# A change to a kernel

A Trainium2 kernel in raw Bass. Each change is traced through the code before it is run; then its result is given, and at the end why.

## The inputs

From the reference program:

~~~python
D_MODEL = 2048
BATCH = 1
SEQ = 256
DEPTH = 2
N_EVEN = (DEPTH + 1) // 2
N_ODD = DEPTH // 2
HEAD_DIM = 128
FOX_HEADS = (D_MODEL // 2) // HEAD_DIM
RET_HEADS = (D_MODEL // 2) // HEAD_DIM
FOX_WIDTH = FOX_HEADS * HEAD_DIM
RET_WIDTH = RET_HEADS * HEAD_DIM
Q_BLOCK = 128
RET_CHUNK = 128
S5_WIDTH = D_MODEL // 2
S5_GROUP = 16
S5_GROUPS = S5_WIDTH // S5_GROUP
S5_STATE = 64
CONV_WIDTH = D_MODEL // 2
CONV_K = 3
MEM_LEN = 256
XA_HEADS = 4
XA_HEAD_DIM = 128
XA_WIDTH = XA_HEADS * XA_HEAD_DIM
D_FF = 4 * D_MODEL
EVEN_IN = 3 * FOX_WIDTH + FOX_HEADS + 4 * RET_WIDTH
ODD_IN = S5_WIDTH + 3 * CONV_WIDTH
MIX_OUT = FOX_WIDTH + RET_WIDTH
EPS = 1e-6
ROPE_BASE = 10000.0
kernel_name = 'hybrid_fox_retnet_s5_shortconv_trunk'
F32 = jnp.float32
~~~

The reference program's inputs, by name, type and shape:

~~~text
x: float32 [1, 256, 2048]
mem: float32 [1, 256, 2048]
norm_mix: float32 [2, 2048]
norm_xattn: float32 [2, 2048]
norm_mlp: float32 [2, 2048]
norm_mem: float32 [2048]
norm_final: float32 [2048]
ab_w_in: float32 [1, 2048, 7176]
ab_b_forget: float32 [1, 8]
ab_w_out: float32 [1, 2048, 2048]
cd_w_in: float32 [1, 2048, 4096]
s5_a_re: float32 [1, 64, 64]
s5_a_im: float32 [1, 64, 64]
s5_b_re: float32 [1, 64, 64, 16]
s5_b_im: float32 [1, 64, 64, 16]
s5_c_re: float32 [1, 64, 16, 64]
s5_c_im: float32 [1, 64, 16, 64]
s5_d: float32 [1, 64, 16]
s5_log_step: float32 [1, 64, 64]
s5_w_glu: float32 [1, 1024, 1024]
conv_w: float32 [1, 3, 1024]
cd_w_out: float32 [1, 2048, 2048]
xa_wq: float32 [2, 2048, 512]
xa_wkv: float32 [2, 2048, 1024]
xa_wo: float32 [2, 512, 2048]
mlp_w1: float32 [2, 2048, 8192]
mlp_w2: float32 [2, 8192, 2048]
~~~

## The kernel

This version passes the check below. Parts that the changes do not touch are left out, as marked.

~~~python
from contextlib import ExitStack
import concourse.bass as bass
import numpy as np
from concourse import mybir
F32 = mybir.dt.float32
F32R = mybir.dt.float32r
BF16 = mybir.dt.bfloat16
I32 = mybir.dt.int32
ACT = mybir.ActivationFunctionType
ALU = mybir.AluOpType
AX = mybir.AxisListType
P = 128
# ... lines 13 to 15 left out
NB = 512
BLOCKS = D // NB
FF = 4 * D
# ... lines 19 to 22 left out
CHUNK = 1024
CHUNKS = FF // CHUNK
G, GC, ST = 64, 16, 64
Q = G // 2
T8 = 8
J = L // T8
GW = T8 * GC
# ... lines 30 to 34 left out
    def at(self, what, plus=0, by=1):
# ... lines 36 to 39 left out
    def bump(self, what, k=1):
        self.n[what] = self.n.get(what, 0) + k
        return self.at(what)
# ... lines 43 to 50 left out
def plan(kind, order=(0, 1, 2, 3), kbase=0):
# ... lines 52 to 66 left out
def trunk(nc, x, mem, norm_mix, norm_xattn, norm_mlp, norm_mem, norm_final, ab_w_in, ab_b_forget,
# ... lines 68 to 71 left out
    with ctx:
        def sb(name, shape, dt=F32):
            return ctx.enter_context(nc.sbuf_tensor(name, shape, dt))
        def sem(name):
            return ctx.enter_context(nc.semaphore(name))
# ... lines 77 to 83 left out
        ident = sb("ident", [P, P])
# ... lines 85 to 99 left out
        def view(at, n, pattern=None, p=P, **sizes):
            assert at + n <= A_SIZE
            a = arena[0:p, at:at + n]
            return a.rearrange(pattern, **sizes) if pattern else a
# ... lines 104 to 108 left out
        s5b = view(4480, 1024, "p (r q c) -> p r q c", r=2, q=Q)
        s5c = view(5504, 1024, "p (r q c) -> p r q c", r=2, q=Q)
        pw = view(6528, 576, "p (r k q) -> p r k q", r=2, k=9)
        pb = view(7104, 512, "p (r k q) -> p r k q", r=2, k=8)
# ... lines 113 to 115 left out
        etab = view(1024, 1024, "p (b q r w) -> p b q r w", b=2, q=2, r=2)
        vtmp = view(2048, 288)
        gtmp = view(2336, 288)
        vtmp2 = view(2624, 288)
        gtmp2 = view(4192, 288)
# ... lines 121 to 128 stand in the diff
        hid = view(0, 1024, "p (b n) -> p b n", b=4)
        rot = view(1024, 1024, "p (t n) -> p t n", t=TOK)
        rtmp = view(2048, 1024, "p (a t h n) -> p a t h n", a=2, t=TOK, h=4)
# ... lines 132 to 139 left out
        fbias = [view(at_, 4 * 384, "p (h n) -> p h n", h=4) for at_ in (1024, 6144)]
# ... lines 141 to 152 left out
        CB = J // T8
# ... lines 154 to 167 left out
        rc = [view(at_, 512) for at_ in (4160, 4672)]
        a8x = view(10432, 512, "p (r k q) -> p r k q", r=2, k=T8)
# ... lines 170 to 172 left out
        a8 = sb("a8", [P, 2, T8, Q])
        onat = view(9408, 1024, "p (t n) -> p t n", t=TOK)
        yy = view(6336, 2048, "p (t n) -> p t n", t=TOK)
        sg = view(4096, 2048, "p (t n) -> p t n", t=TOK)
        gfin = view(6144, 2048)
        fin = view(2048, 4096, "p (t n) -> p t n", t=TOK)
# ... lines 179 to 184 stand in the diff
        uc_d = nc.dram_tensor("uc_d", [G, L, GC], F32, kind="Internal").ap()
        kv_d = nc.dram_tensor("kv_d", [2, P, 1024], F32, kind="Internal").ap()
        t_d = nc.dram_tensor("t_d", [P, G, GW], F32, kind="Internal").ap()
        c_d = nc.dram_tensor("c_d", [8, L], F32, kind="Internal").ap()
        y_d = nc.dram_tensor("y_d", [2, L, Q * GC], F32, kind="Internal").ap()
# ... lines 190 to 198 left out
        at_full = sem("at_full")
        at_free = [sem(f"at_free{b}") for b in range(2)]
# ... lines 201 to 208 left out
        cst = {n: sem(f"ld_{n}") for n in ("id", "cst", "grow", "mrow", "mem", "x", "s5", "ff", "tri", "skip", "gf")}
# ... lines 210 to 221 left out
        t_out = sem("t_out")
        s5_par, s5_sin, s5_lam, s5_inv, s5_pw = (sem(n) for n in (
            "s5_par", "s5_sin", "s5_lam", "s5_inv", "s5_pw"))
# ... lines 225 to 231 stand in the diff
        u_out = sem("u_out")
        uc_in, et_in = ([sem(f"{n}{b}") for b in range(3)] for n in ("uc_in", "et_in"))
        ca_in = [sem(f"ca_in{b}") for b in range(4)]
# ... lines 235 to 243 left out
        par_of = {n: i for i, n in enumerate((
            "lre", "lim", "ls", "step", "k", "r", "e", "mag", "th", "ph", "sin", "cos",
# ... lines 246 to 248 left out
        FW = 1024
        E_COL = {"fq": 0, "fk": FW, "fv": 2 * FW, "rq": 3 * FW + 8, "rk": 4 * FW + 8,
                 "rv": 5 * FW + 8, "rg": 6 * FW + 8}
# ... lines 252 to 267 stand in the diff
        OB = 4 + 14 + 4 + 2 + 4 + 8 * CHUNKS - 1
        block = ctx.enter_context(nc.Block())
        def wait_freed(eng, p, back):
# ... lines 271 to 278 left out
        def table_parts(coef, power, q0, n):
            shape = [P, 2, n, GC]
            cr, ci = (coef[:, r, q0:q0 + 2, :].unsqueeze(2).to_broadcast(shape) for r in range(2))
# ... lines 282 to 287 stand in the diff
            return t[:, i // 2, 2 * (i % 2):2 * (i % 2) + 2]
        def split_weights(t, kind, i):
            v = t[:, i % RING]
            return v.rearrange("p a n -> p (a n)").rearrange("p (k n) -> p k n", k=8) if kind in ("heads", "query") else v
# ... lines 292 to 294 left out
        def _(sp):
            p = Place()
            p.n = {"half": 0, "unit": 0}
            def slab(i, src, first=False):
                if not first:
                    sp.wait_ge(lo_ready, p.at("half", 2 * i + 2 - 8))
                sp.dma_start(raw[:, i], src.rearrange("(k p) n -> p k n", p=P)).then_inc(raw_landed[i], 16)
            def load(kind, w, cols, order=(0, 1, 2, 3), row0=0, first=False, hook=None):
                for i in range(RING):
                    if kind == "query":
                        sp.wait_ge(lo_ready, p.at("half", 2 * i + 2 - 8))
                        for e, (hh, kh) in enumerate(Q_ORDER[2 * i:2 * i + 2]):
                            sp.dma_start(half_weights(raw, kind, 2 * i + e),
                                         w[kh * 1024:(kh + 1) * 1024, hh * P:(hh + 1) * P]
                                         .rearrange("(k p) n -> p k n", p=P)).then_inc(raw_landed[i], 16)
                        continue
                    if kind == "heads":
                        if not first:
                            sp.wait_ge(lo_ready, p.at("half", 2 * i + 2 - 8))
                        sp.dma_start(raw[:, i].rearrange("p a (b n) -> p (a b) n", b=2),
                                     w[(i // 2) * 1024:(i // 2 + 1) * 1024,
# ... lines 316 to 321 stand in the diff
                            sp.wait_ge(lo_ready, p.at("half", 2 * i + 2 - 8))
                        for b in range(2):
                            sp.dma_start(raw[:, i, 2 * b:2 * b + 2], w[i * 256:(i + 1) * 256, b * NB:(b + 1) * NB]
                                         .rearrange("(k p) n -> p k n", p=P)).then_inc(raw_landed[i], 16)
                        continue
                    if kind in ("full", "wide"):
                        c, r = cols[0], order[i] * NB
                    elif kind == "pair":
                        c, r = cols[i % 2], (i // 2) * NB
                    elif kind == "seq":
                        c, r = cols[i // 2], (i % 2) * NB
                    else:
                        c, r = cols[i], 0
                    rows = slice(row0 + r, row0 + r + NB) if isinstance(row0, int) else bass.ds(row0 + r, NB)
                    cc = slice(c, c + NB) if isinstance(c, int) else bass.ds(c, NB)
                    slab(i, w[rows, cc], first)
                    if hook:
# ... lines 339 to 359 stand in the diff
            sp.dma_start(ident[:, :], eye).then_inc(cst["id"], 16)
            for e in range(2):
                sp.dma_start(memt[:, :, e * L:(e + 1) * L], mem[0].rearrange("(t p) n -> p t n", p=P)[
                    :, :, e * L:(e + 1) * L]).then_inc(mem_in[0] if e else mem_first, 16)
                sp.dma_start(raw[:, 0, 2 * e:2 * e + 2], xa_wkv[0][e * L:(e + 1) * L, 0:NB]
                             .rearrange("(k p) n -> p k n", p=P)).then_inc(raw_landed[0] if e else raw_first, 16)
            def small_loads():
                for r0, src in ((MIX, norm_mix), (XAT, norm_xattn), (MLP, norm_mlp)):
                    sp.dma_start(grow[r0:r0 + 32, :], src.rearrange("l (k p) -> (l k) p", p=P))\
                        .then_inc(cst["grow"], 16)
                sp.dma_start(crow[0:24, :], conv_w[0].rearrange("s (k p) -> (s k) p", p=P)).then_inc(cst["grow"], 16)
# ... lines 371 to 377 left out
            for dst, src in ((mask[:, :], causal), (cs[:, :, :, :], rope.rearrange("p (a t n) -> p a t n", a=2, t=TOK)),
                             (bfor[:, :], ab_b_forget[0:1, :].to_broadcast([P, 8]))):
                sp.dma_start(dst, src).then_inc(cst["cst"], 16)
# ... lines 381 to 384 left out
            for n in range(2):
                load("full", xa_wkv[1], [n * NB])
            for name, g in E_UNITS:
                load("full", ab_w_in[0], [E_COL[name] + g * NB])
            for n in range(BLOCKS):
                load("full", ab_w_out[0], [n * NB], order=OUT_ORDER)
            load("query", xa_wq[0], [0])
            load("mixed", xa_wo[0], [n * NB for n in range(4)])
            mlp(0, TAB_CHUNKS)
            def s5_loads(s):
                ks = [k for k in (s - X8_T - 6, s - X8_T - 5) if 0 <= k < 8]
# ... lines 396 to 402 stand in the diff
                        P * k:P * (k + 1)]).then_inc(uc_in[k % 3], 16)
                for k in ks:
                    if k >= 3:
                        sp.wait_ge(at_full, at_before_x + k - 2)
                    sp.dma_start(ETb[k % 3], et_d[:, 4 * k:4 * k + 4]).then_inc(et_in[k % 3], 16)
                for k in (s - Y_T - 4, s - Y_T - 3):
                    if 0 <= k < 16:
                        b = k % 4
                        if k == 0:
                            sp.wait_ge(t_out, 16 * T8)
                            for c in range(2):
                                sp.wait_ge(ca_out[c], 16 * 8)
                            sp.wait_ge(ca_zero, 2)
                        sp.wait_ge(at_full, at_before_y + max(k - 3, 0))
                        for g in range(2):
                            ln = slice(64 * g, 64 * g + 64)
# ... lines 419 to 424 left out
            for o in range(2):
                load("pair", cd_w_out[0], [2 * o * NB, (2 * o + 1) * NB], row0=1024,
                     hook=lambda i, o=o: s5_loads(8 * (8 + o) + 2 * i))
            load("seq", s5_w_glu[0], [0, NB])
            load("pair", cd_w_out[0], [0, NB])
            sp.wait_ge(at_full, at_before_y + 16)
            sp.wait_ge(kv_out, 32)
            sp.dma_start(kvk[:, :, :], kv_d[0].rearrange("p (h n) -> p h n", h=4)).then_inc(kv_in, 16)
            sp.dma_start(kvv[:, :, :], kv_d[1].rearrange("p (t n) -> p t n", t=TOK)).then_inc(kv_in, 16)
# ... lines 434 to 437 left out
            for t in range(TOK):
                sp.wait_ge(fin_ready, t + 1)
                sp.dma_start(out[0][t * P:(t + 1) * P, D // 2:D], fin[:, t, D // 2:D]).then_inc(out_done, 16)
            sp.wait_ge(out_done, 16 * BLOCKS)
        @block.tensor
        def _(pe):
# ... lines 444 to 551 left out
            def open_at():
                n = p.n.setdefault("at", 0)
                if n >= 2:
                    pe.wait_ge(at_free[n % 2], n // 2)
                return at[:, n % 2, :]
            def close_at(last):
                last.then_inc(at_full, 1)
                p.bump("at")
# ... lines 560 to 579 left out
            def s5_rows():
                pe.wait_ge(cst["s5"], 16 * 15)
                bank = open_at()
                close_at(pe.transpose(bank[:, 0:96], s5row[0:96, :], ident[0:96, 0:96]))
                for r in range(2):
                    bank = open_at()
# ... lines 586 to 601 stand in the diff
                        ln = 2 * GC * (2 * r + q)
                        last = mm(bank[ln:ln + 2 * GC, 0:GW], eb[:, b, q, r, :], cz[b][:, q, r, 0:GW])
                close_at(last)
            def s5_params(t):
                if t == ROWS_T:
# ... lines 607 to 615 stand in the diff
                    if i == 5:
                        pe.wait_ge(x_in[u], 16)
                        transpose_block(h[:, :, u * NB:(u + 1) * NB], x_tok, 4 * u)
# ... lines 619 to 636 left out
            def forget_turn():
                n = p.n["at"] - 1
                pe.wait_ge(at_free[n % 2], n // 2 + 1)
# ... lines 640 to 655 left out
            def ret_out(g, hh):
                b = hh % 2
                pe.wait_ge(at_free[decayed[hh][0]], decayed[hh][1])
# ... lines 659 to 835 left out
            def wide_unit(tok, after):
                n0, par_ = p.n["at"], p.n["block"] % 2
                banks = [at[:, (n0 + d) % 2, :] for d in range(2)] + [acc[:, 2 * par_ + d, :] for d in range(2)]
                for i in range(HALVES):
# ... lines 840 to 844 left out
                    for hh, o in enumerate(banks):
                        if i == 0 and hh < 2:
                            pe.wait_ge(at_free[(n0 + hh) % 2], (n0 + hh) // 2)
# ... lines 848 to 856 left out
                        if i == 7 and hh < 3:
                            last.then_inc(at_full if hh < 2 else wide_done, 1)
# ... lines 859 to 892 left out
            def mlp(final, params=None, tables=None):
                apart = TAB_CHUNKS if tables else ()
                trips = CHUNKS - 2 - len(apart)
                def step(first, last, beside=None, t0=0):
                    def u_after(u):
                        def after(i):
                            if first and u == 0:
                                after_pairs(i)
                            if beside:
                                beside(t0 + 8 * u + i)
                        return after
                    if first:
                        wide_unit(x_tok, u_after(0))
                    else:
                        hidden_unit(x_tok, u_after(0))
                    hidden_unit(x_tok, u_after(1))
                    for j in range(4):
                        y_tok[2 * j] = (hid_ready, p.at("hid", j + 1))
                    p.bump("hid", 4)
                    unit("pair", yt, y_tok, u_after(2))
                    def last_after(i):
                        if i == 0:
                            h_block(0, 2)
                        if i == 2:
                            h_block(1, 1)
                    if last and final:
                        final_pair(y_tok)
                    else:
                        unit("pair", yt, y_tok, last_after if last else u_after(3))
# ... lines 922 to 940 left out
            def s5_x(k):
# ... lines 942 to 947 left out
                for q in range(4):
                    for r in range(2):
                        for s in range(2):
                            ln = slice(64 * s, 64 * s + 64)
# ... lines 952 to 1013 left out
        def _(act):
# ... lines 1015 to 1018 left out
            def link(ins):
                steps[0] += 1
                ins.then_inc(act_step, 1)
                act.wait_ge(act_step, steps[0])
# ... lines 1023 to 1062 left out
            def copy_tp(dsts):
                for dst, w in dsts:
                    act.wait_ge(tp_full, p.at("tp", 1))
                    act.activation(dst, tp[:, p.n["tp"] % 2, 0:w], ACT.Copy).then_inc(tp_free[p.n["tp"] % 2], 1)
# ... lines 1067 to 1083 left out
            def at_copy(copies):
                n = p.n["at"]
                act.wait_ge(at_full, n + 1)
                for dst, src in copies(at[:, n % 2, :]):
                    last = act.activation(dst, src, ACT.Copy)
                last.then_inc(at_free[n % 2], 1)
                p.bump("at")
            act.dma_start(mrow[0:16, :], norm_mem.rearrange("(k p) -> k p", p=P)).then_inc(cst["mrow"], 16)
            act.wait_ge(tp_full, 1)
            act.activation(gain[:, MEM:MEM + 16], tp[:, 0, 0:16], ACT.Copy).then_inc(tp_free[0], 1)
# ... lines 1094 to 1096 left out
            def s5_params(t):
                if t == ROWS_T + 3:
                    at_copy(lambda bank: [(par[:, 0:3, :].rearrange("p k q -> p (k q)"), bank[:, 0:96])])
                    for r in range(2):
                        at_copy(lambda bank: [(s5c[:, r].rearrange("p q c -> p (q c)"), bank)])
                if t == SIN_T:
                    act.wait_ge(s5_par, 1)
# ... lines 1104 to 1123 stand in the diff
                for q in range(2):
                    act.dma_start(k_d.rearrange("c (s k q) w -> k q s c w", s=2, q=2)[k, q],
                                  ksb[2 * GC * q:2 * GC * (q + 1), :]).then_inc(k_out, 16)
# ... lines 1127 to 1165 left out
            def softmax_exp(causal, scale=None, row=None):
# ... lines 1167 to 1173 left out
                last.then_inc(*((sm_exp, 1) if causal else (at_free[n % 2], 1)))
# ... lines 1175 to 1177 left out
            def hi_head(kt):
                act.wait_ge(tp_full, p.at("tp", 1))
                act.activation(yt[0][:, kt, :], tp[:, p.n["tp"] % 2, 0:L], ACT.Copy).then_inc(hi_put, 1)
# ... lines 1181 to 1200 left out
            def even_slots(e, i):
                prev = E_UNITS[e - 1] if e else None
                if e == 0 and i == 3:
                    act.wait_ge(half_used, p.at("half"))
                    act.wait_ge(cst["ff"], 16)
                    act.activation(wf2[:, :, 0:8], wff[:, :, 0:8], ACT.Copy).then_inc(ff_hi, 1)
# ... lines 1207 to 1256 left out
            def ro_copy(hh):
                act.wait_ge(tp_full, p.at("tp", 1))
                b = p.n["tp"] % 2
                act.activation(ro[:, :, hh * P:(hh + 1) * P], tp[:, b, 0:L].rearrange("p (t n) -> p t n", t=TOK),
                               ACT.Copy).then_inc(tp_free[b], 1)
# ... lines 1262 to 1333 left out
            def hidden_squares(j, kt0, wide):
                if wide and j == 0:
                    for n in (wide_at[0], wide_at[0] + 1):
                        act.wait_ge(at_free[n % 2], n // 2 + 1)
# ... lines 1338 to 1344 left out
            def mlp(layer, row, next_row, final, params=None, tables=None):
                apart = TAB_CHUNKS if tables else ()
# ... lines 1347 to 1349 left out
                def step(first, last, beside=None, t0=0):
                    def slot_of(u):
                        def slot(i):
                            if beside:
                                beside(t0 + 8 * u + i)
                            if u in (1, 2) and i in (2, 4):
                                hidden_squares(i // 2 - 1, 4 * (u - 1), first and u == 1)
                            if first and u == 0:
                                if i == 1:
                                    hi_parts(xt, 4, MLP + 16 * layer)
                                pair_slots(i, MLP + 16 * layer)
                                if i == 6:
                                    root(row)
                            if last and u == 3:
                                if i == 2:
                                    h_squares(0, 2)
                                if i == 4:
                                    h_squares(1, 1)
                                if not final and i in (3, 5):
                                    hi_parts(xt, 0 if i == 3 else 4, next_row)
                        return slot
                    for u, kind in enumerate(("wide" if first else "heads", "heads", "pair", "pair")):
                        unit(kind, slot_of(u))
# ... lines 1373 to 1389 left out
            def s5_slots(t):
                k = t - 3 - X8_T
                if 0 <= k < 8:
                    act.wait_ge(tp_full, p.at("tp", 1))
                    b = p.n["tp"] % 2
                    act.activation(UT[:, :, 4 * k:4 * k + 4, :], tp[:, b, 0:2 * 4 * J].rearrange(
                        "p (r q j) -> p r q j", q=4, r=2), ACT.Copy).then_inc(tp_free[b], 1)
# ... lines 1397 to 1404 left out
                if 0 <= k < 16:
# ... lines 1406 to 1412 left out
                    act.wait_ge(at_free[n % 2], n // 2 + 1)
                    act.dma_start(y_d.rearrange("s (j i) n -> (s j) i n", i=T8)[
                        :, :, 2 * GC * k:2 * GC * (k + 1)], Yc[:, b]).then_inc(y_out[b], 16)
            def odd_slots(o, i):
# ... lines 1417 to 1434 left out
                if prev and prev[0] == "gb" and i == 5:
                    for b in range(2):
                        act.wait_ge(gb_prod, 2 * prev[1] + b + 1)
                        act.activation(yt[0][:, 8 + 4 * prev[1] + 2 * b:8 + 4 * prev[1] + 2 * b + 2, :],
                                       cv[:, 2 * b:2 * b + 2, :], ACT.Copy).then_inc(hi_put, 1)
# ... lines 1440 to 1447 stand in the diff
            unit("pair", lambda i: odd_slots(8, i))
            def conv_out_slots(i):
# ... lines 1450 to 1457 left out
            unit("pair", conv_out_slots)
# ... lines 1459 to 1497 left out
            for t in range(TOK):
# ... lines 1499 to 1510 left out
                act.activation(hb, hb, ACT.Copy, scale=rstd[:, 7, t:t + 1]).then_inc(fin_act, 1)
# ... lines 1512 to 1514 left out
        def _(dve):
# ... lines 1516 to 1519 left out
            def link(ins):
                steps[0] += 1
                ins.then_inc(dve_step, 1)
                dve.wait_ge(dve_step, steps[0])
            def unit(kind="full", slot=None):
                for i in range(HALVES):
                    dve.wait_ge(hi_ready, p.at("half", i + 1))
                    dve.tensor_tensor(split_weights(wlo, kind, i), half_weights(raw, kind, i),
                                      split_weights(whi, kind, i).bitcast(F32), ALU.subtract).then_inc(lo_ready, 1)
# ... lines 1529 to 1583 left out
                if t == SIN_T - 1:
                    dve.wait_ge(s5_lam, 1)
                    dve.reciprocal(par[:, par_of["t2"], :], par[:, par_of["t1"], :]).then_inc(s5_inv, 1)
# ... lines 1587 to 1593 stand in the diff
                    dve.wait_ge(at_free[n % 2], n // 2 + 1)
                    dve.tensor_tensor(ksb[:, 112:112 + GC], ksb[:, 112:112 + GC], skip[:, k, :],
                                      ALU.add).then_inc(k_sum, 1)
                part = [(k, t - t0) for k, t0 in enumerate(DVE_T) if 0 <= t - t0 < 4]
                if not part:
# ... lines 1599 to 1606 stand in the diff
                    if k == 0:
# ... lines 1608 to 1622 stand in the diff
                    dve.tensor_tensor(t1, cr, pr_, ALU.mult)
                    link(dve.tensor_tensor(t2, ci, pi_, ALU.mult))
                else:
                    if k >= 2:
                        dve.wait_ge(ca_out[b], 16 * (k // 2))
                    dve.tensor_tensor(cz[b][:, :, 0, :].rearrange("p q (i c) -> p q i c", i=9), t1, t2, ALU.add)\
                       .then_inc(s5_re, 1)
# ... lines 1630 to 1649 left out
            def softmax_max(causal, scale=None, row=None, ahead=0):
                n, m = p.n["at"] + ahead, p.bump("sm") - 1
                dve.wait_ge(at_full, n + 1)
                if causal:
# ... lines 1654 to 1660 left out
                    last.then_inc(at_free[n % 2], 1)
                    dve.wait_ge(at_free[n % 2], n // 2 + 1)
# ... lines 1663 to 1673 left out
            def softmax_norm(causal, ahead=0):
                n, m = p.n["at"], p.n["sm"] - 1 - ahead
                dve.wait_ge(*((sm_exp, m + 1) if causal else (at_free[n % 2], n // 2 + 1)))
# ... lines 1677 to 1702 left out
            def decay(g, hh):
                n = p.n["at"]
                dve.wait_ge(at_full, n + 1)
                dve.wait_ge(dec_in[hh % 2], 16 * (2 * g + hh // 2 + 1))
                dve.tensor_tensor(pT[:, hh % 2, 0:L + P], at[:, n % 2, 0:L + P], dec[:, hh % 2, :], ALU.mult)\
                   .then_inc(at_free[n % 2], 1)
# ... lines 1709 to 1721 left out
            def even_slots(e, i):
                prev = E_UNITS[e - 1] if e else None
                two_back = E_UNITS[e - 2] if e >= 2 else None
                if e == 0 and i == 4:
# ... lines 1726 to 1729 left out
                    dve.tensor_tensor(twin[:, :], ident[0:16, 0:8], ident[0:16, 8:16], ALU.add).then_inc(ff_split, 1)
                if e == 1 and i == 1:
                    n = p.n["at"]
                    dve.wait_ge(at_full, n + 1)
                    dve.tensor_reduce(zT16[:, :], at[0:16, n % 2, :].rearrange("p (a n) -> p n a", a=2), AX.X,
                                      ALU.add).then_inc(at_free[n % 2], 1)
# ... lines 1736 to 1741 left out
                if e == 1 and i == 4:
                    p.bump("at")
                    n = p.n["at"]
                    dve.wait_ge(at_full, n + 1)
# ... lines 1746 to 1750 left out
                    last.then_inc(at_free[n % 2], 1)
                    p.bump("at")
                    dve.wait_ge(at_free[n % 2], n // 2 + 1)
                    dve.scalar_tensor_tensor(out=lgt[:, 1], in0=lgt[:, 0], scalar=-1.0, in1=lgt[:, 0],
                                             op0=ALU.mult, op1=ALU.max).then_inc(ff_z, 1)
                if e == 1 and i == 6:
                    dve.wait_ge(ff_act, 1)
                    dve.scalar_tensor_tensor(out=lgt[:, 0], in0=lgt[:, 0], scalar=0.0, in1=lgt[:, 3],
                                             op0=ALU.min, op1=ALU.subtract).then_inc(ff_log, 1)
                if e == 2 and i == 3:
                    n = p.n["at"]
                    dve.wait_ge(at_free[n % 2], n // 2 + 1)
# ... lines 1763 to 1839 left out
            def mlp(layer, m, next_row, final, params=None, tables=None):
                n_wide = p.n["at"]
                p.bump("at", 2)
                def hidden_sum(hh, wide=False):
                    if wide and hh < 2:
                        n = n_wide + hh
                        dve.wait_ge(at_full, n + 1)
                        dve.tensor_reduce(hid[:, hh, :], at[:, n % 2, :].rearrange("p (a n) -> p n a", a=2), AX.X,
                                          ALU.add).then_inc(at_free[n % 2], 1)
# ... lines 1849 to 1851 left out
                    else:
                        dve.wait_ge(half_used, p.at("half", 0 if wide else hh - 3))
# ... lines 1854 to 1858 left out
                def hidden_lo(j, kt0):
                    dve.wait_ge(hid_sq, p.at("hid", 1))
                    k = kt0 + 2 * j
                    dve.tensor_tensor(yt[1][:, k:k + 2, :], hid[:, 2 * j:2 * j + 2, :],
                                      yt[0][:, k:k + 2, :].bitcast(F32), ALU.subtract).then_inc(hid_ready, 1)
                    p.bump("hid")
                apart = TAB_CHUNKS if tables else ()
                trips = CHUNKS - 2 - len(apart)
                def step(first, last, beside=None, t0=0):
                    def slot_of(u):
                        def slot(i):
                            if u in (1, 2):
                                if first and u == 1:
                                    if i == 1:
                                        for hh in range(4):
                                            hidden_sum(hh, True)
                                elif i < 4:
                                    hidden_sum(i)
                                if i in (3, 5):
                                    hidden_lo(i // 2 - 1, 4 * (u - 1))
                            if u == 0 and first:
                                if i == 1:
                                    lo_parts(xt, 4, MLP + 16 * layer)
                                pair_slots(i, MLP + 16 * layer)
                                if i == 6:
                                    mean_square(m)
                                if i == 7:
                                    rms(m, root_count(m))
                                    dve.wait_ge(rstd_ready, m + 1)
                                    link(dve.tensor_tensor(rstd[:, 13 + layer, :], rstd[:, m, :], rstd[:, m, :],
                                                           ALU.mult))
                            elif u == 0:
                                if i == 1:
                                    add_block(2, 2, -2, 13 + layer)
                                if i == 3:
                                    add_block(3, 1, 0, 13 + layer)
                            if u == 3:
                                if i == 1:
                                    add_block(0, 2, -2, 13 + layer)
                                if i == 3:
                                    add_block(1, 1, 0, 13 + layer)
                                if last and not final and i in (4, 6):
                                    lo_parts(xt, 0 if i == 4 else 4, next_row)
                            if beside:
                                beside(t0 + 8 * u + i)
                        return slot
                    for u, kind in enumerate(("wide" if first else "heads", "heads", "pair", "pair")):
                        unit(kind, slot_of(u))
# ... lines 1907 to 1911 left out
                for k in range(len(apart)):
                    step(False, False, tables, 32 * k)
                step(False, True)
            def xq_first(i):
# ... lines 1916 to 1919 left out
                if i == 5:
                    mean_square(2)
                if i == 6:
# ... lines 1923 to 1929 stand in the diff
                    dve.wait_ge(tp_free[(n + b) % 2], (n + b) // 2 + 1)
                for s in range(3):
# ... lines 1932 to 1939 left out
                    link(last)
# ... lines 1941 to 1950 left out
            def scan(m):
                if m == 0:
                    dve.tensor_scalar(a8x[:, 0], a8[:, 1], -1.0, None, ALU.mult)
                    link(dve.tensor_copy(a8x[:, 1], a8[:, 1]))
                    for n in (at_before_x + 6, at_before_x + 7):
                        dve.wait_ge(at_free[n % 2], n // 2 + 1)
                if m < T8 - 1:
                    i = m + 1
                    wide = [P, 2, CB, Q]
# ... lines 1960 to 1962 left out
                else:
                    c = (m - T8 + 1) // 2 + 1
                    r = slice(0, T8 // 2) if (m - T8 + 1) % 2 == 0 else slice(T8 // 2, T8)
                    wide = [P, 2, T8 // 2, Q]
# ... lines 1967 to 2073 left out
        def _(pool):
            steps = [0]
            def link(ins):
                steps[0] += 1
                ins.then_inc(pool_step, 1)
                pool.wait_ge(pool_step, steps[0])
            def tt(o, a, b, op):
                link(pool.tensor_tensor(o, a, b, op))
# ... lines 2082 to 2093 left out
            def load_decay(g, hh):
                n = at_before_ret + 4 * g + hh - 2
                if g or hh >= 2:
                    pool.wait_ge(at_free[n % 2], n // 2 + 1)
# ... lines 2098 to 2135 left out
            def fox_bias(g):
                c3 = c_d[4 * g:4 * g + 4, :].unsqueeze(0)
                pool.dma_start(fbias[g][:, :, 0:P], c3[:, :, 0:P].to_broadcast([P, 4, P])).then_inc(c_in[g], 16)
                pool.dma_start(fbias[g][:, :, P:P + L], c3.to_broadcast([P, 4, L])).then_inc(c_in[g], 16)
# ... lines 2140 to 2163 left out
            for q in range(2):
                for t in range(2):
                    pool.dma_start(skip[2 * GC * q + GC * t:2 * GC * q + GC * (t + 1)], s5_d.rearrange(
                        "a (s k q) c -> q s a k c", s=2, q=2)[q, t].to_broadcast([GC, 16, GC]))\
                        .then_inc(cst["skip"], 16)
            pool.memset(eb, 0.0).then_inc(tab_zero, 1)
# ... lines 2170 to 2176 stand in the diff
                ts(k, v, 1.4426950408889634, 12582912.0, ALU.mult, ALU.add)
                ts(k, k, -12582912.0, None, ALU.add)
                ts(k, k, 128.0, -127.0, ALU.min, ALU.max)
# ... lines 2180 to 2250 left out
            pool.tensor_scalar(pw[:, 1, :, :], pw[:, 1, :, :], -1.0, None, ALU.mult).then_inc(prep_done, 1)
            pool.wait_ge(prep_done, 1)
            for k in range(16):
                b, q0 = k % 2, 2 * k
                if k == 0:
                    link(pool.memset(ksb[:, 0:112], 0.0))
                    eye4 = [ident[0:4 * GC, GC * v:GC * (v + 1)] for v in range(4)]
                    tt(same, eye4[0], eye4[1], ALU.add)
                    tt(same, same, eye4[2], ALU.add)
                    tt(same, same, eye4[3], ALU.add)
                    pool.wait_ge(cst["skip"], 64)
                    tt(skip, skip, same.unsqueeze(1).to_broadcast([4 * GC, 16, GC]), ALU.mult)
# ... lines 2263 to 2276 stand in the diff
                tt(t1, cr, pi_, ALU.mult)
# ... lines 2278 to 2284 stand in the diff
                pool.wait_ge(s5_im, k + 1)
            pool.wait_ge(k_out, 32 * 16)
            for i in range(T8):
                pool.dma_start(t_d[i * GC:(i + 1) * GC], k_d[:, :, 112 - GC * i:240 - GC * i]).then_inc(t_out, 16)
            for g in range(2):
# ... lines 2290 to 2292 left out
                for t in range(TOK):
                    pool.dma_start(uc_d.rearrange("g (t p) c -> t p g c", t=TOK)[
                        t, :, g * Q:(g + 1) * Q, :], onat[:, t, :].rearrange("p (g c) -> p g c", c=GC))\
# ... lines 2296 to 2310 left out
            for b in range(2):
                wait_block(OB + 8 + 4 + 2 + 4 + 2 + 4 + 8 * CHUNKS - 1 - 4 + b)
# ... lines 2313 to 2347 left out
~~~

## The check

Each version is built for the chip and then run in the instruction-level simulator with its race detector on. The run must end, and the outputs must be finite and agree with the reference within bounds. A version can fail by a data race, a semaphore race, a deadlock, NaN or inf, wrong values, a read of memory that it has not written, or a refusal by the build. The simulator fills memory that was never written with NaN and refuses most reads of bytes that still belong to an earlier tile.

## Change 1, to the kernel above

~~~diff
--- before.py
+++ after.py
@@ -121,8 +121,10 @@
         vtmp3 = view(2912, 288)
         ksb = view(3200, 240, p=2 * 2 * GC)
         same = view(3440, GC, p=2 * 2 * GC)
-        skip = view(8192, 256, "p (k c) -> p k c", p=2 * 2 * GC, k=16)
-        ets = view(3680, 512)
+        vlast, glast = (view(at_, 64, "p (a q c) -> p a q c", a=2, q=2) for at_ in (3456, 3520))
+        skip = view(3680, 256, "p (k c) -> p k c", p=2 * 2 * GC, k=16)
+        fac = view(8192, 2048, "p (b f q r w) -> p b f q r w", b=2, f=2, q=2, r=2)
+        fput = [view(8192 + 512 * v, 512) for v in range(3)]
         cz = [view(at_, 576, "p (q r w) -> p q r w", q=2, r=2) for at_ in (7616, 10240)]
         eb = view(10816, 256, "p (b q r w) -> p b q r w", b=2, q=2, r=2)
         nat = view(0, 1024, "p (t n) -> p t n", t=TOK)
@@ -179,6 +181,8 @@
         acc = ctx.enter_context(nc.psum_tensor("acc", [P, 4, NB], F32))
         tp = ctx.enter_context(nc.psum_tensor("tp", [P, 2, NB], F32))
         at = ctx.enter_context(nc.psum_tensor("at", [P, 2, NB], F32))
+        fb_d = nc.dram_tensor("fb_d", [GC, Q, 2, P], F32, kind="Internal").ap()
+        fp_d = nc.dram_tensor("fp_d", [T8, Q, 2, P], F32, kind="Internal").ap()
         et_d = nc.dram_tensor("et_d", [P, Q, 2, GW], F32, kind="Internal").ap()
         ca_d = nc.dram_tensor("ca_d", [P, Q, 2, 144], F32, kind="Internal").ap()
         k_d = nc.dram_tensor("k_d", [GC, G, 240], F32, kind="Internal").ap()
@@ -225,7 +229,8 @@
         s5_re, s5_im = sem("s5_re"), sem("s5_im")
         s5_used = sem("s5_used")
         k_part, k_sum = sem("k_part"), sem("k_sum")
-        et_out, k_out = sem("et_out"), sem("k_out")
+        f_out, f_in = sem("f_out"), [sem(f"f_in{b}") for b in range(2)]
+        et_out, k_out = [sem(f"et_out{b}") for b in range(2)], sem("k_out")
         ca_out = [sem(f"ca_out{b}") for b in range(2)]
         prep_done, tab_zero = sem("prep_done"), sem("tab_zero")
         ksb_zero = sem("ksb_zero")
@@ -252,16 +257,18 @@
         O_UNITS = [("u", 0), ("u", 1), ("h", 0), ("gc", 0), ("gb", 0), ("h", 1), ("gc", 1), ("gb", 1)]
         O_COL = {"u": 0, "h": 1024, "gb": 2048, "gc": 3072}
         OUT_ORDER = (2, 3, 0, 1)
-        TAB_CHUNKS = (4, 5, 6)
-        DVE_T = [max(6 * k - 2, 0) for k in range(16)]
-        CHUNK_T = [6 * k + 1 for k in range(16)]
+        TAB_CHUNKS = (3, 4, 5, 6)
+        FACTOR_T, STORE_T = (0, 2, 4), 16
+        DVE_T = [32 + 6 * k - 2 for k in range(16)]
+        CHUNK_T = [32 + 6 * k + 1 for k in range(16)]
         ROWS_T, SIN_T = 8, 29
         X8_T, SCAN_T, Y_T = 25, 39, 53
         SCALE = float(HD) ** -0.5
         at_before_ret = 3
         at_before_rows = at_before_ret + 8 + 8 + 4 + 2
-        at_before_tab = at_before_rows + 3
-        at_before_x = at_before_tab + 2 * 16
+        at_before_factors = at_before_rows + 3
+        at_before_tab = at_before_factors + 3
+        at_before_x = at_before_tab + 16
         at_before_y = at_before_x + 8
         gains_put = [4, 3]
         tp_before_u = 3 + 2 * (4 + 4 + 2 + 8 + 2) + 8 + 16 + 2 * 12 + 8
@@ -282,6 +289,9 @@
             pr_, pi_ = (power[:, r, 0:n, q0:q0 + 2].rearrange("p i q -> p q i").unsqueeze(3).to_broadcast(shape)
                         for r in range(2))
             return cr, ci, pr_, pi_
+        def last_parts(q0):
+            return ([s5b[:, r, q0:q0 + 2, :] for r in range(2)],
+                    [pb[:, r, T8 - 1, q0:q0 + 2].unsqueeze(2).to_broadcast([P, 2, GC]) for r in range(2)])
         def half_weights(t, kind, i):
             if kind in ("heads", "query"):
                 return t[:, i // 2].rearrange("p a n -> p (a n)").rearrange("p (k h n) -> p h k n", k=8, h=2)[:, i % 2]
@@ -316,6 +326,8 @@
                                        slice(cols[0] + (i % 2) * 256, cols[0] + (i % 2 + 1) * 256)
                                        if isinstance(cols[0], int) else bass.ds(cols[0] + (i % 2) * 256, 256)]
                                      .rearrange("(k p) n -> p k n", p=P)).then_inc(raw_landed[i], 16)
+                        if hook:
+                            hook(i)
                         continue
                     if kind == "mixed" and i < 2:
                         if not first:
@@ -339,21 +351,46 @@
                         hook(i)
                 p.bump("half", 8)
                 p.bump("unit")
+            def factor_loads(s):
+                if s == STORE_T:
+                    for a in range(2):
+                        n = at_before_factors + a
+                        sp.wait_ge(at_free[n % 2], n // 2 + 1)
+                        for t in range(2):
+                            sp.dma_start(fb_d.rearrange("c (v q) r w -> v q c (r w)", q=8)[2 * a + t],
+                                         fput[a][:, 256 * t:256 * (t + 1)]).then_inc(f_out, 16)
+                    n = at_before_factors + 2
+                    sp.wait_ge(at_free[n % 2], n // 2 + 1)
+                    sp.dma_start(fp_d.rearrange("(h m) q r w -> (m q) h (r w)", h=2), fput[2]).then_inc(f_out, 16)
+                k = (s - 28) // 6
+                if (s - 28) % 6 == 0 and 0 <= k < 16:
+                    if k == 0:
+                        sp.wait_ge(f_out, 16 * 5)
+                    if k >= 2:
+                        sp.wait_ge(s5_re, k - 1)
+                        sp.wait_ge(s5_im, k - 1)
+                    for f, v in enumerate((fb_d, fp_d)):
+                        rows = v[:, 2 * k:2 * k + 2].rearrange("m q r w -> m (q r w)").unsqueeze(1 if f else 0)
+                        sp.dma_start(fac[:, k % 2, f].rearrange("p q r w -> p (q r w)"),
+                                     rows.to_broadcast([T8, GC, 512])).then_inc(f_in[k % 2], 16)
             def mlp(layer, apart=()):
-                def step(c, first=False):
+                def step(c, first=False, t0=None):
                     w1, w2 = mlp_w1[layer], mlp_w2[layer]
-                    load("wide" if first else "heads", w1, [c * CHUNK])
-                    load("heads", w1, [c * CHUNK + NB])
-                    load("pair", w2, [0, NB], row0=c * CHUNK)
-                    load("pair", w2, [2 * NB, 3 * NB], row0=c * CHUNK)
+                    def hook(u):
+                        return None if t0 is None else lambda i: factor_loads(t0 + 8 * u + 2 * i)
+                    load("wide" if first else "heads", w1, [c * CHUNK], hook=hook(0))
+                    load("heads", w1, [c * CHUNK + NB], hook=hook(1))
+                    load("pair", w2, [0, NB], row0=c * CHUNK, hook=hook(2))
+                    load("pair", w2, [2 * NB, 3 * NB], row0=c * CHUNK, hook=hook(3))
                 trips = CHUNKS - 2 - len(apart)
                 step(0, True)
                 with sp.Fori(0, trips) as r:
                     p.enter(r, {"half": 32, "unit": 4})
                     step(r + 1)
                     p.leave(trips)
-                for c in (*apart, CHUNKS - 1):
-                    step(c)
+                for v, c in enumerate(apart):
+                    step(c, t0=32 * v)
+                step(CHUNKS - 1)
             def load_mem(b):
                 sp.dma_start(memt[:, :, b * NB:(b + 1) * NB], mem[0].rearrange("(t p) n -> p t n", p=P)[
                     :, :, b * NB:(b + 1) * NB]).then_inc(mem_in[b], 16)
@@ -396,7 +433,8 @@
                 for k in ks:
                     if k == 0:
                         sp.wait_ge(u_out, 64)
-                        sp.wait_ge(et_out, 16 * 16)
+                        for b in range(2):
+                            sp.wait_ge(et_out[b], 16 * 8)
                     if k >= 3:
                         sp.wait_ge(tp_full, tp_before_u + k - 2)
                     sp.dma_start(Ucb[k % 3], uc_d.rearrange("(s q) (j i) c -> (q j) s (i c)", s=2, i=T8)[
@@ -586,16 +624,21 @@
                     for t in range(4):
                         last = pe.transpose(bank[:, t * P:(t + 1) * P], craw[:, r, t, :], ident[:, :])
                     close_at(last)
+            def s5_factors(v):
+                if v == 0:
+                    assert p.n["at"] == at_before_factors
+                    pe.wait_ge(prep_done, 1)
+                bank = open_at()
+                for t in range(2):
+                    for r in range(2):
+                        block = pb[:, r, 4 * t:4 * t + 4, :] if v == 2 else s5b[:, r, 8 * (2 * v + t):8 * (2 * v + t + 1), :]
+                        last = pe.transpose(bank[:, (2 * t + r) * P:(2 * t + r + 1) * P],
+                                            block.rearrange("p a b -> p (a b)"), ident[:, :])
+                close_at(last)
             def s5_chunk(k):
                 b = k % 2
                 pe.wait_ge(s5_re, k + 1)
                 pe.wait_ge(s5_im, k + 1)
-                bank = open_at()
-                for q in range(2):
-                    for r in range(2):
-                        last = pe.transpose(bank[:, (2 * q + r) * P:(2 * q + r + 1) * P],
-                                            etab[:, b, q, r, :], ident[:, :])
-                close_at(last)
                 bank = open_at()
                 for r in range(2):
                     for q in range(2):
@@ -607,9 +650,10 @@
                     assert p.n["at"] == at_before_rows
                     s5_rows()
             def s5_tables(t):
-                if t == 0:
-                    assert p.n["at"] == at_before_tab
+                if t in FACTOR_T:
+                    s5_factors(FACTOR_T.index(t))
                 if t in CHUNK_T:
+                    assert p.n["at"] == at_before_tab + CHUNK_T.index(t)
                     s5_chunk(CHUNK_T.index(t))
             for u in range(4):
                 def after(i, u=u):
@@ -1104,20 +1148,19 @@
                     act.activation(par[:, par_of["sin"], :], par[:, par_of["th"], :], ACT.Sin)
                     act.activation(par[:, par_of["cos"], :], par[:, par_of["ph"], :], ACT.Sin).then_inc(s5_sin, 1)
             def s5_tables(t):
+                if t - 4 in FACTOR_T:
+                    at_copy(lambda bank: [(fput[FACTOR_T.index(t - 4)], bank)])
                 if t - 4 not in CHUNK_T:
                     return
                 k = CHUNK_T.index(t - 4)
                 b = k % 2
-                if k:
-                    act.wait_ge(et_out, 16 * k)
-                at_copy(lambda bank: [(ets, bank)])
                 n = p.n["at"]
                 act.wait_ge(*((k_out, 32 * k) if k else (ksb_zero, 1)))
                 act.wait_ge(at_full, n + 1)
                 act.activation(ksb[:, 112:240], at[2 * 2 * GC:P, n % 2, 0:GW], ACT.Copy).then_inc(k_part, 1)
                 p.bump("at")
-                act.wait_ge(at_free[(n - 1) % 2], (n - 1) // 2 + 1)
-                act.dma_start(et_d[:, 2 * k:2 * k + 2].rearrange("p q r w -> p (q r w)"), ets).then_inc(et_out, 16)
+                act.dma_start(et_d[:, 2 * k:2 * k + 2].rearrange("p q r w -> p (q r w)"),
+                              etab[:, b].rearrange("p q r w -> p (q r w)")).then_inc(et_out[b], 16)
                 act.dma_start(ca_d[:, 2 * k:2 * k + 2].rearrange("p q r w -> p (q r w)"),
                               cz[b].rearrange("p q r w -> p (q r w)")).then_inc(ca_out[b], 16)
                 act.wait_ge(k_sum, k + 1)
@@ -1440,8 +1483,8 @@
                         p.bump("his")
                         p.bump("tp")
                 s5_slots(8 * o + i)
-            act.wait_ge(et_out, 16 * 16)
             for b in range(2):
+                act.wait_ge(et_out[b], 16 * 8)
                 act.wait_ge(ca_out[b], 16 * 8)
             for o in range(8):
                 unit("full", lambda i, o=o: odd_slots(o, i))
@@ -1587,7 +1630,7 @@
             def re_tables(t):
                 if t - 4 in CHUNK_T:
                     k = CHUNK_T.index(t - 4)
-                    n = at_before_tab + 2 * k + 1
+                    n = at_before_tab + k
                     dve.wait_ge(k_part, k + 1)
                     dve.tensor_tensor(ksb[:, 112:240], at[0:2 * 2 * GC, n % 2, 0:GW], ksb[:, 112:240],
                                       ALU.add).then_inc(at_free[n % 2], 1)
@@ -1599,8 +1642,7 @@
                     return
                 (k, part), = part
                 b, q0 = k % 2, 2 * k
-                e = etab[:, b, :, 0, :].rearrange("p q (i c) -> p q i c", i=T8)
-                tv = vtmp3[:, 0:2 * GW].rearrange("p (q i c) -> p q i c", q=2, i=T8)
+                e, tv = etab[:, b, :, 0, :], vtmp3[:, 0:2 * P].rearrange("p (q w) -> p q w", q=2)
                 t1 = vtmp2.rearrange("p (q i c) -> p q i c", q=2, i=9)
                 t2 = vtmp.rearrange("p (q i c) -> p q i c", q=2, i=9)
                 if part == 0:
@@ -1608,15 +1650,21 @@
                         dve.wait_ge(prep_done, 1)
                         dve.wait_ge(tab_zero, 1)
                     if k >= 2:
-                        dve.wait_ge(at_full, at_before_tab + 2 * (k - 1))
-                    br, bi, pbr, pbi = table_parts(s5b, pb, q0, T8)
+                        dve.wait_ge(at_full, at_before_tab + k - 1)
+                        dve.wait_ge(et_out[b], 16 * (k // 2))
+                    dve.wait_ge(f_in[b], 32 * (k // 2 + 1))
+                    (br, bi), (pbr, pbi) = ((fac[:, b, f, :, r, :] for r in range(2)) for f in range(2))
                     dve.tensor_tensor(e, br, pbr, ALU.mult)
-                    link(dve.tensor_tensor(tv, bi, pbi, ALU.mult))
+                    dve.tensor_tensor(tv, bi, pbi, ALU.mult)
+                    (br, bi), (pbr, pbi) = last_parts(q0)
+                    dve.tensor_tensor(vlast[:, 0], br, pbr, ALU.mult)
+                    link(dve.tensor_tensor(vlast[:, 1], bi, pbi, ALU.mult))
                 elif part == 1:
-                    link(dve.tensor_tensor(e, e, tv, ALU.subtract))
+                    dve.tensor_tensor(e, e, tv, ALU.subtract)
                     for s in range(2):
                         ln = slice(64 * s, 64 * s + 64)
-                        last = dve.tensor_copy(eb[ln, b, :, 0, s * GC:(s + 1) * GC], e[ln, :, T8 - 1, :])
+                        last = dve.tensor_tensor(eb[ln, b, :, 0, s * GC:(s + 1) * GC], vlast[ln, 0], vlast[ln, 1],
+                                                 ALU.subtract)
                     link(last)
                 elif part == 2:
                     cr, ci, pr_, pi_ = table_parts(s5c, pw, q0, 9)
@@ -1923,7 +1971,7 @@
                     rms(2, root_count(2))
             attention_and_out(0, xq_first, 2, MLP)
             mlp(0, 3, MIX + 16, False, s5_params, re_tables)
-            p.bump("at", 2 * 16)
+            p.bump("at", 3 + 16)
             def convolve(g):
                 n = p.n["tp"]
                 for b in range(2):
@@ -2170,7 +2218,7 @@
             pool.wait_ge(tab_zero, 1)
             T = {n: par[:, i, :] for n, i in par_of.items()}
             X = [ptmp[:, i, :] for i in range(16)]
-            for n in range(at_before_rows, at_before_tab):
+            for n in range(at_before_rows, at_before_factors):
                 pool.wait_ge(at_free[n % 2], n // 2 + 1)
             def exp_into(o, v, tmp):
                 k, r, y, t = tmp
@@ -2263,14 +2311,18 @@
                     pool.memset(gtmp[:, 0:1], 0.0).then_inc(ksb_zero, 1)
                     pool.wait_ge(ksb_zero, 1)
                 if k >= 2:
-                    pool.wait_ge(at_full, at_before_tab + 2 * (k - 1))
+                    pool.wait_ge(at_full, at_before_tab + k - 1)
                     pool.wait_ge(ca_out[b], 16 * (k // 2))
-                e = etab[:, b, :, 1, :].rearrange("p q (i c) -> p q i c", i=T8)
-                br, bi, pbr, pbi = table_parts(s5b, pb, q0, T8)
-                tv = gtmp[:, 0:2 * GW].rearrange("p (q i c) -> p q i c", q=2, i=T8)
+                    pool.wait_ge(et_out[b], 16 * (k // 2))
+                pool.wait_ge(f_in[b], 32 * (k // 2 + 1))
+                e, tv = etab[:, b, :, 1, :], gtmp[:, 0:2 * P].rearrange("p (q w) -> p q w", q=2)
+                (br, bi), (pbr, pbi) = ((fac[:, b, f, :, r, :] for r in range(2)) for f in range(2))
                 tt(e, br, pbi, ALU.mult)
                 tt(tv, bi, pbr, ALU.mult)
                 tt(e, e, tv, ALU.add)
+                (br, bi), (pbr, pbi) = last_parts(q0)
+                tt(glast[:, 0], br, pbi, ALU.mult)
+                tt(glast[:, 1], bi, pbr, ALU.mult)
                 cr, ci, pr_, pi_ = table_parts(s5c, pw, q0, 9)
                 t1 = gtmp2.rearrange("p (q i c) -> p q i c", q=2, i=9)
                 t2 = gtmp.rearrange("p (q i c) -> p q i c", q=2, i=9)
@@ -2278,7 +2330,7 @@
                 tt(t2, ci, pr_, ALU.mult)
                 for s in range(2):
                     ln = slice(64 * s, 64 * s + 64)
-                    link(pool.tensor_copy(eb[ln, b, :, 1, s * GC:(s + 1) * GC], e[ln, :, T8 - 1, :]))
+                    tt(eb[ln, b, :, 1, s * GC:(s + 1) * GC], glast[ln, 0], glast[ln, 1], ALU.add)
                 last = pool.tensor_tensor(cz[b][:, :, 1, :].rearrange("p q (i c) -> p q i c", i=9), t1, t2,
                                           ALU.subtract)
                 last.then_inc(s5_im, 1)
~~~

### Trace

1. Hunks in order.
 - Views: `skip` moves from 8192 to 3680..3936. `ets` (3680..4192) goes. `vlast`/`glast` take 3456..3584, `fac` 8192..10240 and `fput` 8192..9728.
 - DRAM `fb_d`, `fp_d`; semaphores `f_out`, `f_in[2]`, `et_out[2]`.
 - Schedule: `TAB_CHUNKS` has four entries, `DVE_T`/`CHUNK_T` shift by 32, and `at` counts change.
 - `last_parts`; the SP `heads` hook, `factor_loads` and `mlp` hooks; `et_out` waits.
 - PE: `s5_factors`, one bank per chunk. ACT: factor copies, `et_d` stored from `etab`.
 - DVE: new part 0/1, waits, bump. Pool: same for the imaginary side.

2. Space. `same` ends at 3456 and `vlast` is 2·2·16 = 64 words, so `glast` ends at 3584 and `skip` starts at 3680, ending below `gtmp2` (4192). `cz[0]` ends at 8192 where `fac` begins; `fac` is 2·2·2·2·128 = 2048 words and ends where `cz[1]` begins. No overlap among table-time buffers except `fput` with `fac`.

3. Counts. `at_before_rows` = 25, factors 28, tab 31, x 47, y 55. PE opens 28, 29, 30, then 31+k. ACT bumps three times in `at_copy` and once per chunk. DVE bumps 3+16 and uses n = 31+k. Does odd 47 break a bank choice? Printed users take `n % 2` and `n // 2`, and layer 0's wide unit starts at 23, also odd. Consistent.

4. Chunk cover. CHUNKS = 8 and trips = 8−2−4 = 2: chunks 1, 2, then 3..6, then 7, on SP by `step(c, t0=32 * v)` and on DVE by `tables, 32 * k`. Beside-time runs 0..127; the last needed is `t - 4` = 123, so t = 127 is just in range.

5. Factor layout. For v = 0, t = 0 the transposed block is `s5b[:, r, 0:8, :]`, giving bank partition q·16+c and columns (t, r, state). The store to `"c (v q) r w -> v q c (r w)"[2 * a + t]` walks q then c, matching. For `fput[2]`, partition is m·32+q with t choosing entry 4t+m; `"(h m) q r w -> (m q) h (r w)"` matches with h = t. A [8,16,256] DRAM side against a [128,256] SBUF side has the kind of split the `k_d` store already uses ([2,16,240] against 32 lanes).

6. Product layout. `fac` partition is (m, c): `fb_d` rows repeat over m by `unsqueeze(0)`, `fp_d` rows over c by `unsqueeze(1)`. Formerly `(i c)` became the partition after the transpose, so `et_d` keeps its [i·16+c, q, r, state] content: real br·pbr − bi·pbi, imaginary br·pbi + bi·pbr. `eb` needs entry T8−1 of `pb` untransposed; `last_parts` reads exactly that. Its operands are [64,2,16], all starting at lane 0 or 64.

7. Stores and fills on SP. Are the times hit? SP's s is `t0 + 8 * u + 2 * i`, always even; 16 and 28+6k (28, 34, …, 118) are even. Heads and pair both call the hook. At s = 16 the waits are `at_free` for 28, 29, 30, released by ACT at t = 4, 6, 8. Five stores add 80, and k = 0 waits `16 * 5`, covering DRAM visibility and the overlap of `fput` with `fac`. The Trainium skill states that only the full increment shows a DMA's data landed; the full sum is awaited.

8. `fac` reuse. k = 2 waits `s5_re` and `s5_im` ≥ 1, chunk 0 finished on DVE and Pool; k = 15 waits ≥ 14, chunk 13. DVE's readers precede the part-3 increment in its queue with linked steps between; Pool links each. `f_in[b]` reaches 32 per fill: k = 0 awaits 32, k = 2 awaits 64, k = 15 awaits 256. A later fill starts only after both consumers have passed the earlier wait, so no increments mix.

9. `etab` reuse. The removed transposes and `ets` copy took their waits along. ACT now sends `etab[:, b]` after `act.wait_ge(at_full, n + 1)`; PE raised that after waiting for both `s5_re` and `s5_im`, so both halves are written. For k = 2, DVE and Pool wait `et_out[0]` ≥ 16, chunk 0's store; for k = 15, `et_out[1]` ≥ 112, seven stores. Final waits of 128 per parity equal eight stores each. The dropped `at_free[(n - 1) % 2]` only covered the `ets` write.

10. `eb` reuse: `at_before_tab + k - 1` at k = 2 is 32, reached when chunk 0 closes (n = 31). Correct for one bank per chunk.

11. Deadlock. PE's factor 2 at t = 4 needs bank 28 freed by ACT slot 4, which needs only PE's t = 0. Chunk k at PE t = 33+6k needs DVE part 3 at t = 33+6k. DVE at 30+6k needs the fill at s = 28+6k, itself needing DVE t = 21+6k, and `et_out` from ACT t = 25+6k. SP at s = 16 waits for ACT t = 8, whose weights were loaded earlier. PE's `prep_done` wait at t = 0 (now chunk 3) stands one chunk earlier than where DVE formerly waited at t = 0 (chunk 4). No cycle.

12. Part 0/1 neighbours on DVE: four products, `link` on the last, then the subtract. The Trainium skill warns that same-engine read-after-write is unsafe without a wait; the linked wait stands after the in-order producers. `vlast` is rewritten six slots later, after linked uses. Bank sharing: DVE reads its half of the bank after `k_part`, so ACT is done. The factor transposes run after `prep_done`, when `s5b` and `pb` are final.

13. `skip` at its new address: its Pool DMA still precedes `pool.memset(eb, 0.0)` and the parameter preparation, whereas `ets` was written only at chunk time. Do `par`, `ptmp`, `craw` or `s5row` lie over 3680..3936? Those views are among the left-out lines, so this stays open. Similarly, later users of `fac`'s space such as `onat` come after ACT's t = 127 wait on chunk 15.

14. Forecast: every printed count, layout and wait closes. The riskiest new access is the `fac` fill over `fput` and over older factors, closed by `sp.wait_ge(f_out, 16 * 5)` and the `s5_re`/`s5_im` waits. The residual doubt is a race or wrong values at `skip`'s early load. A pass is the likelier outcome.

Verdict before the run: it passes the check (chance of passing: 71 in 100).

### Result

The version passed the check. It also gave the right result on a Trainium2 chip.

## Why change 1 passed

A near version deadlocked:

~~~text
DeadlockException: Deadlock detected!
simulate(): machine quiescent with 64 timeline(s) still parked — deadlock:
  core 0 I-13371: parked on SemWait { wait: SyncWait { sync_type: semaphore, id: 118, ant_name: Some("at_full"), wait_mode: sem_ge_imm, wait_value: Some(31), wait_reg: None }, receive_overhead_ns: 8 }
  core 0 I-16222: parked on SemWait { wait: SyncWait { sync_type: semaphore, id: 110, ant_name: Some("hi_ready"), wait_mode: sem_ge_imm, wait_value: Some(298), wait_reg: None }, receive_overhead_ns: 7 }
[cut]
~~~

From that version to this one:

~~~diff
--- before.py
+++ after.py
@@ -230,5 +230,4 @@
         s5_used = sem("s5_used")
         k_part, k_sum = sem("k_part"), sem("k_sum")
-        f_put = sem("f_put")
         f_out, f_in = sem("f_out"), [sem(f"f_in{b}") for b in range(2)]
         et_out, k_out = [sem(f"et_out{b}") for b in range(2)], sem("k_out")
@@ -356,9 +355,11 @@
                 if s == STORE_T:
                     for a in range(2):
-                        sp.wait_ge(f_put, a + 1)
+                        n = at_before_factors + a
+                        sp.wait_ge(at_free[n % 2], n // 2 + 1)
                         for t in range(2):
                             sp.dma_start(fb_d.rearrange("c (v q) r w -> v q c (r w)", q=8)[2 * a + t],
                                          fput[a][:, 256 * t:256 * (t + 1)]).then_inc(f_out, 16)
-                    sp.wait_ge(f_put, 3)
+                    n = at_before_factors + 2
+                    sp.wait_ge(at_free[n % 2], n // 2 + 1)
                     sp.dma_start(fp_d.rearrange("(h m) q r w -> (m q) h (r w)", h=2), fput[2]).then_inc(f_out, 16)
                 k = (s - 28) // 6
@@ -1149,8 +1150,5 @@
             def s5_tables(t):
                 if t - 4 in FACTOR_T:
-                    n = p.n["at"]
-                    act.wait_ge(at_full, n + 1)
-                    act.activation(fput[FACTOR_T.index(t - 4)], at[:, n % 2, :], ACT.Copy).then_inc(f_put, 1)
-                    p.bump("at")
+                    at_copy(lambda bank: [(fput[FACTOR_T.index(t - 4)], bank)])
                 if t - 4 not in CHUNK_T:
                     return
~~~

The place where the near version broke was the release of the three factor turns. PE opens turns 28, 29 and 30, and `open_at` waits `pe.wait_ge(at_free[n % 2], n // 2)`: 14, 14 and 15. With one release per turn, the even turns 0 to 26 give `at_free[0]` 14 and the odd turns 1 to 27 give `at_free[1]` 14. Turns 28 and 29 therefore open; turn 30 needs the fifteenth release, that of turn 28. Here ACT gives it through `at_copy`, whose `last.then_inc(at_free[n % 2], 1)` follows the copy into `fput`.

The near version's copy ended in `.then_inc(f_put, 1)` and never raised `at_free`. PE would stop before the third factor, so `at_full` would stay at 30. The message shows a wait for `at_full` 31, which matches ACT's `n + 1` for n = 30. The parked `hi_ready` 298 is likely downstream; the message does not name its engine.

SP's store now waits on the same release, at 15, 15 and 16. The rule is in the code: each turn opened must be released once. The pass on a chip was reported; no chip run of the near version is shown.

The trace in hindsight. Step 11 decided it: "factor 2 at t = 4 needs bank 28 freed by ACT slot 4" is the dependency the near version broke, though the trace did not quote the `at_copy` line that increments `at_free`. Step 7 has the matching SP waits right. Step 1 is slightly off in "`DVE_T`/`CHUNK_T` shift by 32": the first `DVE_T` entry was `max(6 * k - 2, 0)` = 0 and is now 30, a shift of 30. Step 6's "Its operands are [64,2,16]" holds only for the add or subtract into `eb`; the operands of `last_parts` itself are `[P, 2, GC]`, 128 by 2 by 16. Step 13 left the views around `skip` open and rested on left-out lines for `onat`; the run reported no fault from either. Step 14 called the `fac` fill the riskiest access, whereas the near run failed at the bank release.

To carry over. When a change adds turns to a rotating PSUM bank pair, check that the consumer of each new turn increments the same semaphore that the opener of the turn two later waits on, and count it.
